# A change to a kernel

A Trainium2 kernel in Tile. Each change is traced through the code before it is run; then its result is given, and at the end why.

## The inputs

From the reference program:

~~~python
D_MODEL = 1024
BATCH = 1
SEQ = 128
DEPTH = 2
DEC_BATCH = 1
DEC_SEQ = 512
PAST_LEN = 128
GRID_W = 64
MIX_WIDTH = D_MODEL
A_WIDTH = MIX_WIDTH // 2
A_HEADS = 4
A_DV = A_WIDTH // A_HEADS
A_DK = A_DV
QK = A_HEADS * A_DK
CONV_K = 3
DELTA_CHUNK = 64
B_WIDTH = MIX_WIDTH // 4
B_GROUPS = 4
B_GC = B_WIDTH // B_GROUPS
SGU_CHUNK = 128
C_WIDTH = MIX_WIDTH - A_WIDTH - B_WIDTH
POOL_WINDOWS = (2, 4, 8, 16)
C_GC = C_WIDTH // len(POOL_WINDOWS)
IN_SPLITS = (QK, QK, A_WIDTH, A_WIDTH, 2 * A_HEADS, 2 * A_HEADS, B_WIDTH, B_WIDTH, C_WIDTH)
IN_COLS = sum(IN_SPLITS)
FF_HIDDEN = ((8 * D_MODEL // 3 + 255) // 256) * 256
N_MOD = 6
EPS = 1e-6
kernel_name = 'hybrid_delta_sgu_pool_dit_step'
_first_inputs = setup_inputs
_narrow_inputs = setup_inputs
~~~

The reference program's inputs, by name, type and shape:

~~~text
x_prompt: float32 [1, 128, 1024]
x_sample: float32 [1, 512, 1024]
state_delta: float32 [1, 2, 2, 4, 128, 128]
c: float32 [1, 1024]
c_ctx: float32 [1024]
w_in: float32 [2, 1024, 2832]
conv_w: float32 [2, 3, 1536]
a_log: float32 [2, 2, 4]
dt_bias: float32 [2, 2, 4]
delta_norm_g: float32 [2, 128]
sgu_norm_g: float32 [2, 256]
w_spatial: float32 [2, 4, 128, 128]
b_spatial: float32 [2, 4, 128]
w_pool: float32 [2, 4, 64, 64]
pool_scale: float32 [2, 256]
w_out: float32 [2, 1024, 1024]
norm1_g: float32 [2, 1024]
norm2_g: float32 [2, 1024]
w_mod: float32 [2, 1024, 6144]
b_mod: float32 [2, 6144]
w_gu: float32 [2, 1024, 5632]
w_down: float32 [2, 2816, 1024]
norm_f: float32 [1024]
~~~

## The kernel

This version passes the check below. Parts that the changes do not touch are left out, as marked.

~~~python
from contextlib import ExitStack
import numpy as np
import concourse.bass as bass
import concourse.tile as tile
from concourse import mybir
from concourse._compat import with_exitstack
F32 = mybir.dt.float32
F32R = mybir.dt.float32r
I32 = mybir.dt.int32
AF = mybir.ActivationFunctionType
ALU = mybir.AluOpType
AX = mybir.AxisListType
D = 1024
P = 128
NT = 640
NL = 512
KT = D // P
DEPTH = 2
NH = 4
FF = 2816
EPS = 1e-6
NCH = 5
HALF = NT // 2
XW = NT + 2
# ... lines 25 to 27 left out
POUT = 1
PUMPS = {'log0': (0, 0), 'k00': (0, 0), 'q00': (1, 2), 'sgu0': (1, 1), 'z0': (0, 1), 'v10': (1, 1), 'q10': (0, 0), 'v00': (1, 0), 'k10': (0, 1), 'pool0': (1, 0)}
ENG = {"gul11": "a", "kd10": "a", "conv_k01": "a", "conv_v10": "v", "gul00": "v", "mtc10": "v", "pumpmix0": "a", "kd11": "v", "gul01": "v", "mtc01": "a", "conv_q00": "v", "conv_v00": "v", "kd00": "a", "conv_q10": "a", "conv_k00": "v", "conv_q11": "a", "conv_v01": "a", "conv_v11": "a", "gul10": "a", "kn11": "a", "kn01": "a", "msb": "v", "pumpout0": "a", "dec01": "a", "conv_k11": "a", "dec00": "s", "pumpffn0": "a", "mtc11": "v", "mtc00": "a", "kd01": "a"}
# ... lines 31 to 36 stand in the diff
def host_constants():
    f = np.float32
    p = np.arange(P)
    cols = {}
    cols["ones"] = np.ones((P, P), f)
# ... lines 42 to 47 left out
    cols["ident"] = np.eye(P, dtype=f)
# ... lines 49 to 56 left out
    col = np.concatenate([np.sin(cl), np.cos(cl)], -1).astype(f)
# ... lines 58 to 60 left out
    for nm, seg in (("l", GRID_W), ("c", P)):
        for g, win in enumerate(POOL_WINDOWS):
            b = np.zeros((P, P), f)
            for t in range(P):
                s0, pos = t // seg * seg, t % seg
                lo = min(max(pos - win // 2, 0), seg)
# ... lines 67 to 74 left out
    return np.ascontiguousarray(np.concatenate(list(cols.values()), axis=1)), off
CONSTS, CO = host_constants()
@with_exitstack
def tile_hybrid_step(ctx: ExitStack, tc: tile.TileContext,
# ... lines 79 to 84 left out
    const = ctx.enter_context(tc.tile_pool(name="const", bufs=1))
    wp = ctx.enter_context(tc.tile_pool(name="wp", bufs=1))
    hhp = ctx.enter_context(tc.tile_pool(name="hhp", bufs=1))
    sm = ctx.enter_context(tc.tile_pool(name="sm", bufs=1))
    dram = ctx.enter_context(tc.tile_pool(name="dram", bufs=1, space=bass.MemoryType.DRAM))
    ps = ctx.enter_context(tc.tile_pool(name="ps", bufs=1, space=PSUM))
    mark = dbg or (lambda label: None)
    def acc():
        return ps.tile([P, 512], F32, tag="acc", name="acc", bufs=3)
    def dl():
        return ps.tile([P, 512], F32, tag="dl", name="dl", bufs=3)
    def md():
        return ps.tile([P, 512], F32, tag="md", name="md", bufs=2)
    def mm(o, l, r, st, sp, **kw):
        return nc.tensor.matmul(o, lhsT=l, rhs=r, start=st, stop=sp, **kw).ins
    recent = {}
    def tt(o, a, b, op):
        recent["v"] = nc.vector.tensor_tensor(o, a, b, op=op).ins
    def stt(o, a, s, b, op0, op1):
        recent["v"] = nc.vector.scalar_tensor_tensor(o, a, s, b, op0=op0, op1=op1).ins
    def ts(o, a, s1, s2, op0, op1=None):
        if op1 is None:
            recent["v"] = nc.vector.tensor_scalar(o, a, s1, None, op0=op0).ins
        else:
            recent["v"] = nc.vector.tensor_scalar(o, a, s1, s2, op0=op0, op1=op1).ins
# ... lines 110 to 117 left out
    def copy(key, o, i, default):
        if ENG.get(key, default) == "a":
            nc.scalar.copy(o, i)
        else:
            nc.vector.tensor_copy(o, i)
    def act(o, i, f, **kw):
        recent["a"] = nc.scalar.activation(o, i, f, **kw).ins
    class at:
        def __init__(self, key):
            self.n = PRI.get(key, 0)
        def __enter__(self):
            tc.cur_priority -= self.n
        def __exit__(self, *a):
            tc.cur_priority += self.n
    tc.cur_priority += 20000
    def behind(ins, prev):
        if prev is not None:
            tc.add_manual_dep(ins, prev.name, mybir.DependencyInfo(mybir.DependencyClass.NoSync,
                                                                   mybir.DependencyReason.DATA), reason="queue order")
# ... lines 137 to 141 left out
    def in_turn(key, ins):
        behind(ins, recent.get(key))
        recent[key] = ins
    ADD, MUL, SUB = ALU.add, ALU.mult, ALU.subtract
# ... lines 146 to 152 left out
    mod = const.tile([P, DEPTH, 2, 48], F32, name="mod")
    sc1 = const.tile([P, DEPTH, 2, 2, KT], F32, name="sc1")
    one1 = const.tile([P, 1], F32, name="one1")
    O_N1, O_N2, O_CW, O_DN = 16, 32, 48, 120
    bmod = prm2[:, 0:96].rearrange("p (l n) -> p l n", l=DEPTH)
    O_PS, O_SG = 96, 100
    NCST = CO["ident"][0]
    cst = const.tile([P, NCST], F32, name="cst")
    def C(k):
        o, n = CO[k]
        return cst[:, o:o + n]
    ones = C("ones")
# ... lines 165 to 171 stand in the diff
        og = (O_N1 if which == 0 else O_N2) + 8 * l
        for s in range(2):
            stt(sc1[:, l, which, s, k0:k1], mod[:, l, s, o + k0:o + k1], 1.0, prm1[:, og + k0:og + k1], ADD, MUL)
    SIXTHS = [(0, 2), (0, 4), (0, 3), (0, 5), (1, 1), (1, 0), (1, 2), (1, 4), (1, 3), (1, 5)]
    steps = [(l, w * D + c0, k) for l, w in SIXTHS for c0 in (0, 512) for k in range(KT)]
    ps_ = {"i": 0, "j": 0, "ma": None, "wm": {}, "due": None, "at": "mix0"}
    def mod_sums(l, c0, ma):
        t0 = c0 // P
        if ps_["at"] != "ffn0":
            for s in range(2):
                pt = md()
# ... lines 183 to 190 left out
        for s in range(2):
            pt = md()
            nc.vector.transpose(pt, ma[:, s])
            nc.vector.tensor_reduce(ms[:, s], pt.rearrange("p (c n) -> p c n", n=32), op=ADD, axis=AX.X)
        pt = md()
# ... lines 196 to 201 left out
        if c0 in (D + 512, 4 * D + 512):
            mod_scale(l, 0 if c0 < 2 * D else 1)
    def pump(n=1):
        with at("pump"):
            pump_(n)
    def pump_(n):
        for _ in range(n):
# ... lines 209 to 235 left out
    def pump_to(l, w):
        n = 2 * KT * (SIXTHS.index((l, w)) + 1)
        while ps_["i"] < n:
            pump()
        if ps_["i"] == n and ps_["due"] is not None:
            mod_sums(*ps_["due"])
            ps_["due"] = None
    def wload(parts, kn, n):
        w32 = wp.tile([P, 1024], F32, tag="w32", name="w32", bufs=W32)
        v = w32[:, 0:kn * n].rearrange("p (k n) -> p k n", k=kn)
        for ap, k0, kk in parts:
            with at("load"):
                in_turn("w", nc.sync.dma_start(v[:, k0:k0 + kk, :], ap.rearrange("(k p) n -> p k n", p=P)).ins)
        return v
    def wsplit(v):
        with at("split"):
            return wsplit_(v)
    def wsplit_(v):
        kn, n = v.shape[1:]
        wh = wp.tile([P, 1024], F32R, tag="wH", name="wh", bufs=WHL)
        wl = wp.tile([P, 1024], F32R, tag="wL", name="wl", bufs=WHL)
# ... lines 257 to 262 left out
        wh, wl = (t[:, 0:m].rearrange("p (k n) -> p k n", k=kn) for t in (wh, wl))
# ... lines 264 to 269 left out
    def wblock(parts, kn, n):
        return wsplit(wload(parts, kn, n))
    def hht(name):
        return hhp.tile([P, XW], F32R, tag="hh", name=name, bufs=16)
    def mm3(o, wh, wl, hi, lo, first, last, **kw):
        a = mm(o, wh, hi, first, False, **kw)
        mm(o, wh, lo, False, False, **kw)
        return a, mm(o, wl, hi, False, last, **kw)
    def mmk(o, wb, k, xk, sl):
        hi, lo = xk
        if len(wb) == 1:
            a = mm(o, wb[0][k], hi[:, sl], k == 0, False)
            return a, mm(o, wb[0][k], lo[:, sl], False, k == KT - 1)
        return mm3(o, wb[0][k], wb[1][k], hi[:, sl], lo[:, sl], k == 0, k == KT - 1)
    def gemm_xs(wb, xs, evac, pumps=(1, 1), done=None):
        for half in range(2):
# ... lines 286 to 294 left out
                bt = sm.tile([P, 2], F32, tag="bt", name="bt", bufs=6)[0:o.shape[0], :]
# ... lines 296 to 300 left out
    def gemm_act(wb, ks, xs, evac, n=1):
        wh, wl = wb
        for half in range(2):
            sl = slice(half * HALF, half * HALF + HALF)
            o = acc()[:, 0:HALF]
            for i, k in enumerate(ks):
                hi, lo = xs[i]
                mm3(o, wh[k], wl[k], hi[:, sl], lo[:, sl], i == 0, i == len(ks) - 1)
            evac(o, half)
            pump(n)
    def rsqrt(y, a, t):
        yi = y.bitcast(I32)
        ts(yi, a.bitcast(I32), 1, None, ALU.logical_shift_right)
        ts(yi, yi, -1, 0x5f3759df, MUL, ADD)
        for _ in range(3):
            stt(t, y, -0.5, a, MUL, MUL)
            tt(t, t, y, MUL)
            stt(y, t, 1.5, y, ADD, MUL)
    class Norm:
        def __init__(self, l, which):
            self.l, self.which, self.xs, self.n = l, which, [None] * KT, 0
            self.ss = sm.tile([P, NT], F32, tag="ss", name="ss", bufs=1)
        def shift(self, k):
            l = self.l
            hi, lo = self.xs[k]
            sh = (0 if self.which == 0 else 24) + k
            nc.gpsimd.tensor_copy(hi[:, 0:2], mod[:, l, :, sh])
            nc.gpsimd.tensor_tensor(lo[:, 0:2], mod[:, l, :, sh], hi[:, 0:2], op=SUB)
        def add(self, k, xk, sq, shift=True):
            l, which = self.l, self.which
            hi, lo = hht("xhi"), hht("xlo")
            for a, b, s in FULL:
                col = sc1[:, l, which, s, k:k + 1]
                act(hi[:, 2 + a:2 + b], xk[:, a:b], AF.Copy, scale=col)
                stt(lo[:, 2 + a:2 + b], xk[:, a:b], col, hi[:, 2 + a:2 + b], MUL, SUB)
            self.xs[k] = (hi, lo)
            if shift:
                self.shift(k)
            if sq is not None:
                self.square(k, xk, sq)
# ... lines 341 to 347 left out
        def rstd(self, after=None):
            st = sm.tile([P, 3, NCH], F32, tag="st", name="st", bufs=2)
# ... lines 350 to 358 left out
        def finish(self, after=None):
            r = self.rstd(after)
            rst = sm.tile([P, NT], F32, tag="rst", name="rst", bufs=1)
            tt(self.ss.rearrange("p (c n) -> p c n", c=NCH), ident.unsqueeze(1).to_broadcast([P, NCH, P]),
               r.unsqueeze(2).to_broadcast([P, NCH, P]), MUL)
            for q0, q1 in ((0, 512), (512, NT)):
                pd = dl()
                mm(pd[:, 0:q1 - q0], ones, self.ss[:, q0:q1], True, True)
                nc.scalar.copy(rst[:, q0:q1], pd[:, 0:q1 - q0])
            return rst
    def resid(l, gate, n, xk):
        def f(o, half):
            for a, b, s in SEG[half]:
                stt(xk[:, a:b], o[:, a - half * HALF:b - half * HALF],
                    mod[:, l, s, gate + n:gate + n + 1], xk[:, a:b], MUL, ADD)
        return f
    wsp = tc.alloc_tile_pool(name="wsh", bufs=1, side="right")
    with tc.tile_pool(name="xin", bufs=1) as xp:
# ... lines 377 to 401 left out
        def first_w(pool, j, c0, kp=KT):
# ... lines 403 to 408 left out
        def first_mod(ws, c0, pool=None):
            with at("first"):
                first_mod_(ws, c0, pool)
        def first_mod_(ws, c0, pool):
# ... lines 413 to 418 left out
            pt = md()
# ... lines 420 to 426 left out
        for ch in range(NCH):
            xn = xp.tile([P, D], F32, name=f"xn{ch}")
            nc.sync.dma_start(xn, x_sample[0, ch * P:(ch + 1) * P, :] if ch < 4 else x_prompt[0])
            xns.append(xn)
        wsc = [first_w(xp, 0, D)]
        k0b = wblock([(w_in[0, :, C_K:C_K + P], 0, KT)], KT, P)
        wsc.append(first_w(xp, 1, D + 512))
        k1w = wload([(w_in[0, :, C_K + P:C_K + 2 * P], 0, KT)], KT, P)
        lgw = wm_tile()[:, 0:128].rearrange("p (k n) -> p k n", k=KT)
        nc.sync.dma_start(lgw, w_in[0, :, C_L:C_L + 16].rearrange("(k p) n -> p k n", p=P))
        lgb = wsplit(lgw)
        q0w = wload([(w_in[0, :, C_Q:C_Q + P], 0, KT)], KT, P)
        wsh = [first_w(wsp, 0, 0), first_w(wsp, 1, 512, KT - WM + 1)]
        for i, k in enumerate(("ident", "NID", "V0", "V1")):
# ... lines 441 to 449 stand in the diff
        pv = pos[:, o:o + 288].rearrange("p (k c) -> p k c", c=72)
        v = "p k (r w) -> p k r w"
        for ch in range(NCH):
            for kh in range(2):
                pt = dl()
                for j in range(4):
                    k = 4 * kh + j
                    nc.tensor.transpose(pt[:, j * P:(j + 1) * P], xns[ch][:, k * P:(k + 1) * P], ident)
                pt = pt.rearrange("p (k n) -> p k n", k=4)
                dst = xall[:, 4 * kh:4 * kh + 4, ch * P:(ch + 1) * P]
                if ch == 4:
                    nc.scalar.copy(dst, pt)
# ... lines 462 to 480 left out
        sb = sm.tile([P, NT], F32, tag="rst", name="sb", bufs=1)
# ... lines 482 to 484 left out
                sq = xp.tile([P, NT], F32, tag="sq", name="sq", bufs=1)
# ... lines 486 to 504 left out
    for l in range(DEPTH):
        xs = nrm.xs
        with ExitStack() as es:
            pa_, pb_ = (es.enter_context(tc.tile_pool(name=f"{t}{l}", bufs=1, reuse_waits="tile")) for t in ("ma", "mb"))
# ... lines 509 to 511 left out
            if l == 0:
                def stay(t, bufs=1):
                    return pb_.tile([P, NT], F32R, tag=t, name=f"e{t}", bufs=bufs)
                keep = {"k": [stay("vn0"), stay("vn1"), stay("dT", 2), stay("dT", 2)], "q": [stay(f"on{i}") for i in range(4)]}
                def kept(w, t, c0):
                    kn, n = w.shape[1:]
                    blocks = ([], [])
                    while len(blocks[0]) < kn:
# ... lines 520 to 522 left out
                        th, tl = (keep[t][j][:, c:c + m * n].rearrange("p (k n) -> p k n", n=n) for j in (i, 2 + i))
# ... lines 524 to 530 left out
                split = recent["v"]
                early = {C_L: (lgb, acc()[0:32, 0:HALF]), C_K: (k0b, acc()[:, 0:HALF]),
                         C_K + P: (k1b, acc()[:, 0:HALF]), C_Q: (q0b, dl()[:, 0:HALF])}
                for cs in ((C_L, C_K), (C_K + P, C_Q)):
                    for k in range(KT):
                        for c0 in cs:
                            mmk(early[c0][1], early[c0][0], k, xs[k], slice(HALF + 2, XW))
                with at("rst"):
                    rst = nrm.finish(split)
                for j in range(2):
                    first_mod(wsh[j], 512 * j)
                for k in range(KT):
# ... lines 543 to 551 stand in the diff
                return (pb_ if tag == "dT" else pa_).tile([P, NT if tag == "dT" else 512], F32, tag=tag, name=name, bufs={"dT": 2, "bw": 2, "spp": 1}[tag])
            def big(name):
                return (pc_ if name in ("qT2", "qT3", "vn2", "vn3") else pb_).tile([P, NT], F32, tag=name, name=name, bufs=1)
# ... lines 555 to 557 left out
            zs = vn[1:2] + qT[0:2] + vn[0:1]
            on = [big(f"on{h}") for h in range(NH)]
            kn = [big(f"kn{h}") for h in range(NH)]
            lt = pb_.tile([P, NCH, 16], F32, name="lt")
            g40 = pb_.tile([P, 40], F32, name="g40")
# ... lines 563 to 566 left out
            def wcol(c0, n):
                return wblock([(w_in[l, :, c0:c0 + n], 0, KT)], KT, n)
            mark(f"logit{l}")
            lgT = cwt("lgT", "raw")
            def ev_log(o, half, bt):
                sl = slice(half * HALF, half * HALF + HALF)
# ... lines 573 to 673 left out
                so = pb_.tile([P, 10], F32, tag="sq", name="sq", bufs=1)
# ... lines 675 to 955 left out
            def ev_act(dst, f):
                def g(o, half, bt):
                    sl = slice(half * HALF, half * HALF + HALF)
                    tt(dst[:, sl], o, rst[:, sl], MUL)
                    for a, b, s in SEG[half]:
                        act(dst[:, a:b], dst[:, a:b], f, bias=bt[:, s:s + 1])
                return g
# ... lines 963 to 968 left out
            yb = [None] * 4
            pl = {"free": []}
            def mixt():
                fr = pl["free"]
                if not fr:
                    for tag in ("MT", "QK"):
                        t = pc_.tile([P, 4, NT], F32R, tag=tag, name=f"mix{tag}", bufs=1)
                        fr += [t[:, i, :] for i in range(4)]
                    for tag in ("Z", "ZT", "SI", "S16", "qT2", "qT3", "vn2", "vn3"):
                        fr.append(pc_.tile([P, NT], F32R, tag=tag, name=f"mix{tag}", bufs=1))
                return fr.pop(0)
            def pool():
# ... lines 981 to 987 stand in the diff
                o0 = CO["Bl0"][0]
                for i in range(2):
# ... lines 990 to 994 left out
                for g in range(4):
                    rows = slice(64 * (g % 2), 64 * (g % 2) + 64)
                    nc.gpsimd.dma_start(bsp[rows, g // 2, :], b_spatial[l, g].partition_broadcast(64))
                    nc.gpsimd.dma_start(wpl[rows, g // 2, rows], w_pool[l, g])
                dT = [sgt("dT", "dT") for _ in range(2)]
                for gp in range(2):
                    for q0, q1 in ((0, 4), (4, 5)):
                        pd = md()
                        for cch in range(q0, q1):
# ... lines 1004 to 1009 left out
                        nc.scalar.copy(dT[gp][:, q0 * P:q1 * P], pd[:, 0:(q1 - q0) * P])
                pl["dT"], pl["wpl"], pl["bsp"] = dT, wpl, bsp
            def branches():
                dT, wpl, bsp = pl["dT"], pl["wpl"], pl["bsp"]
# ... lines 1014 to 1020 stand in the diff
                for i in range(3):
                    w = 512 if i < 2 else 256
                    sq = cwt("vsq", "cv")
                    act(sq[:, 0:w], vg[i][:, 0:w], AF.Square)
                    nc.vector.tensor_reduce(so[:, 0, 8 * i:8 * i + w // 64], sq[:, 0:w].rearrange("p (g n) -> p g n", n=64),
                                            op=ADD, axis=AX.X)
                ts(so[:, 1], so[:, 0], 1.0 / 64, EPS, MUL, ADD)
                rsqrt(so[:, 0], so[:, 1], so[:, 2])
                for i in range(3):
                    w = 512 if i < 2 else 256
                    v3 = vg[i][:, 0:w].rearrange("p (g n) -> p g n", n=64)
                    tt(v3, v3, so[:, 0, 8 * i:8 * i + w // 64].unsqueeze(2).to_broadcast([P, w // 64, 64]), MUL)
# ... lines 1033 to 1035 left out
                pt = md()
                for g in range(NH):
                    nc.tensor.transpose(pt[:, g * P:(g + 1) * P], wn[:, g * P:(g + 1) * P], ident)
# ... lines 1039 to 1045 stand in the diff
                        pd = md()
                        for cch in range(q0, q1):
                            for gg in range(2):
# ... lines 1049 to 1052 left out
                        n = q1 - q0
                        sl = slice(q0 * P, q1 * P)
                        stt(yy[:, sl].rearrange("p (c t) -> p c t", c=n), pd[:, 0:n * P].rearrange("p (c t) -> p c t", c=n),
                            prm2[:, O_SG + 2 * l + gp:O_SG + 2 * l + gp + 1],
                            bsp[:, gp, :].unsqueeze(1).to_broadcast([P, n, P]), MUL, ADD)
# ... lines 1058 to 1064 stand in the diff
                    nc.scalar.copy(hi[:, 0:NT], kT[gp])
                    tt(lo[:, 0:NT], kT[gp], hi[:, 0:NT], SUB)
                    yb[gp] = (hi, lo)
                    hi, lo = mixt(), mixt()
                    for half in range(2):
                        sl = slice(half * HALF, half * HALF + HALF)
                        pd = md()
                        mm(pd[:, 0:HALF], wpl[:, gp, :], dT[gp][:, sl], True, True)
                        col = prm2[:, O_PS + 2 * l + gp:O_PS + 2 * l + gp + 1]
                        act(hi[:, sl], pd[:, 0:HALF], AF.Copy, scale=col)
                        stt(lo[:, sl], pd[:, 0:HALF], col, hi[:, sl], MUL, SUB)
# ... lines 1076 to 1109 left out
            with at(f"pool{l}"):
                pool()
            mark(f"chain1{l}")
            with at(f"chain1{l}"):
                chain(1)
            with at(f"br{l}"):
                branches()
            mark(f"opost0{l}")
            with at(f"opost0{l}"):
                opost(0)
            mark(f"opost1{l}")
# ... lines 1121 to 1244 stand in the diff
_OUTS = [((1, 128, 1024), "float32"), ((1, 512, 1024), "float32"), ((1, 2, 2, 4, 128, 128), "float32")]
def kernel(**inputs):
# ... lines 1247 to 1256 left out
    for name, a in arrays.items():
        args.append(nc.dram_tensor(name, a.shape, _mybir.dt.from_np(a.dtype), kind="ExternalInput").ap())
    for i, (shape, dtype) in enumerate(_OUTS):
        dt = _mybir.dt.from_np(_np.dtype(dtype))
        args.append(nc.dram_tensor(f"out_{i}_dram", shape, dt, kind="ExternalOutput").ap())
# ... lines 1262 to 1265 left out
~~~

## The check

Each version is built for the chip and then run in the instruction-level simulator with its race detector on. The run must end, and the outputs must be finite and agree with the reference within bounds. A version can fail by a data race, a semaphore race, a deadlock, NaN or inf, wrong values, a read of memory that it has not written, or a refusal by the build. The simulator fills memory that was never written with NaN and refuses most reads of bytes that still belong to an earlier tile. Tile gives a tile its slot at its first write; tiles of one tag take their slots in the order in which the code first writes them, while other ready work may be reordered; a deadlock over slots is found when the kernel is built.

## Change 1, to the kernel above

~~~diff
--- before.py
+++ after.py
@@ -31,6 +31,10 @@
 GW, NB = 3, 2
 PRI = {"first": 1000, "rst": 80, "inverse10": 2000, "queries11": -230, "po": 240, "opost00": 180, "chain00": -220, "keys00": 530, "values00": -420, "br0": 200, "prep01": -170, "split": 70, "opost10": -30, "prep10": 430, "values11": 220, "chain11": 1000, "chain10": 10, "inverse01": 420, "keys10": 200, "evac": -10, "opost11": 50, "chain01": -300, "keys11": -100, "queries10": 130, "kept": -1000, "conv": -70, "br1": 10, "add": -100, "opost01": 100, "prep00": 50, "inverse11": -10, "values10": -30}
 W32, WM, WHL = 2, 3, 2
+PIECES, NPL = (4, 4, 4, 4, 4, 2), (4, 3)
+NACT, NFT, NS = 4, 5, 3
+PPL, PDN, DPUMP = 2, 1, ((0, 1), (0, 0))
+NEED = {"P2": ("g",), "P1": (), "P5": ("S1",), "P6": ("S2",), "P7": ("S3",), "P4": ("u2",), "P3": ("S4",)}
 C_Q, C_K, C_V, C_Z, C_L, C_U, C_VB, C_PP = 0, 512, 1024, 1536, 2048, 2064, 2320, 2576
 SEG = {0: [(0, 320, 0)], 1: [(320, 512, 0), (512, 640, 1)]}
 FULL = [(0, NL, 0), (NL, NT, 1)]
@@ -165,7 +169,6 @@
     rr = {k: const.tile([P, P], F32R, name=f"r_{k}") for k in ("V0", "V1", "NID", "ident")}
     ident = rr["ident"].bitcast(F32)
     quarters = const.tile([P, 32], F32, name="quarters")
-    selr = const.tile([P, 15, P], F32R, name="selr")
     xd = [dram.tile([P, NT], F32, name=f"xd{k}") for k in range(KT)]
     def mod_scale(l, which, k0=0, k1=KT):
         o = 8 if which == 0 else 32
@@ -441,9 +444,6 @@
             nc.vector.tensor_copy(rr[k], ng[:, i * P:(i + 1) * P])
         mark("xload")
         nrm = Norm(0, 0)
-        for j in range(15):
-            nc.gpsimd.tensor_copy(selr[:, j, :].rearrange("p (b i) -> p b i", i=16),
-                                  ident.rearrange("p (b i) -> p b i", i=16)[:, :, j:j + 1].to_broadcast([P, 8, 16]))
         xall = xp.tile([P, KT, NT], F32, name="xall")
         xks = [xall[:, k, :] for k in range(KT)]
         o = CO["row0"][0] - O0
@@ -543,9 +543,13 @@
                     nrm.shift(k)
                 wsp.release()
             pc_ = es.enter_context(tc.tile_pool(name=f"mc{l}", bufs=1, reuse_waits="tile"))
+            selr = pb_.tile([P, 15, P], F32R, name="selr")
+            for j in range(15):
+                nc.gpsimd.tensor_copy(selr[:, j, :].rearrange("p (b i) -> p b i", i=16),
+                                      ident.rearrange("p (b i) -> p b i", i=16)[:, :, j:j + 1].to_broadcast([P, 8, 16]))
             def gemm_in(c0, n, evac, key):
                 wb, done = early.pop(c0, None) or (wcol(c0, n), None)
-                gemm_xs(wb, xs, evac, PUMPS.get(f"{key}{l}", (0, 1)), done)
+                gemm_xs(wb, xs, evac, PUMPS.get(f"{key}{l}", DPUMP[l]), done)
             def cwt(name, tag):
                 return pa_.tile([P, 644], F32, tag=tag, name=name, bufs={"raw": 2, "cv": 1}[tag])
             def sgt(name, tag):
@@ -981,7 +985,7 @@
                 mark(f"pool{l}")
                 pT = on[2:4]
                 for i in range(2):
-                    gemm_xs(wcol(C_PP + i * P, P), xs, ev_act(pT[i], AF.Identity), PUMPS.get(f"pool{l}", (0, 1)))
+                    gemm_xs(wcol(C_PP + i * P, P), xs, ev_act(pT[i], AF.Identity), PUMPS.get(f"pool{l}", DPUMP[l]))
                 pn = zs[1:4]
                 to_nat(pT, lambda cch: pn[cch // 2][:, (cch % 2) * 256:(cch % 2) * 256 + 256])
                 bnd = [sgt("bnd", "bw") for _ in range(2)]
@@ -1014,7 +1018,7 @@
                 mark(f"sgu{l}")
                 vT = kT[0:2]
                 for i in range(2):
-                    gemm_xs(wcol(C_VB + i * P, P), xs, ev_act(vT[i], AF.Gelu_apprx_tanh), PUMPS.get(f"sgu{l}", (0, 1)))
+                    gemm_xs(wcol(C_VB + i * P, P), xs, ev_act(vT[i], AF.Gelu_apprx_tanh), PUMPS.get(f"sgu{l}", DPUMP[l]))
                 vg = qT[0:2] + vn[0:1]
                 to_nat(vT, lambda cch: vg[cch // 2][:, (cch % 2) * 256:(cch % 2) * 256 + 256])
                 so = pb_.tile([P, 3, 20], F32, tag="so", name="so2", bufs=1)
@@ -1039,7 +1043,7 @@
                 nc.scalar.copy(wsT[:, 0:512], pt)
                 uT = kT[0:2]
                 for i in range(2):
-                    gemm_xs(wcol(C_U + i * P, P), xs, ev_act(uT[i], AF.Gelu_apprx_tanh), PUMPS.get(f"sgu{l}", (0, 1)))
+                    gemm_xs(wcol(C_U + i * P, P), xs, ev_act(uT[i], AF.Gelu_apprx_tanh), PUMPS.get(f"sgu{l}", DPUMP[l]))
                 for gp in range(2):
                     yy = cwt("yy", "cv")[:, 0:NT]
                     for q0, q1 in ((0, 4), (4, 5)):
@@ -1058,7 +1062,7 @@
                     tt(uT[gp], yy, uT[gp], MUL)
                 mark(f"z{l}")
                 for h in range(NH):
-                    gemm_xs(wcol(C_Z + h * P, P), xs, ev_act(zs[h], AF.Silu), PUMPS.get(f"z{l}", (0, 1)))
+                    gemm_xs(wcol(C_Z + h * P, P), xs, ev_act(zs[h], AF.Silu), PUMPS.get(f"z{l}", DPUMP[l]))
                 mark(f"ymix{l}")
                 for gp in range(2):
                     hi, lo = mixt(), mixt()
@@ -1121,124 +1125,358 @@
             with at(f"opost1{l}"):
                 opost(1)
         mark(f"out{l}")
-        with tc.tile_pool(name=f"fx{l}", bufs=1, reuse_waits="tile") as xpool, tc.tile_pool(name=f"ft{l}", bufs=1, reuse_waits="tile") as ftp, tc.tile_pool(name=f"ff{l}", bufs=1, reuse_waits="tile") as fp:
+        with ExitStack() as fs:
+            xpool, acp, ftp = (fs.enter_context(tc.tile_pool(name=f"{t}{l}", bufs=1, reuse_waits="tile")) for t in ("fx", "fa", "ft"))
             x = [xpool.tile([P, NT], F32, name=f"x{k}") for k in range(KT)]
             for n in range(KT):
                 nc.scalar.dma_start(x[n], xd[n])
             def ft(name):
-                return ftp.tile([P, NT], F32, tag="ft", name=name, bufs=4)
+                return ftp.tile([P, HALF], F32, tag="ft", name=name, bufs=NFT)
             ps_["at"] = f"out{l}"
             pump_to(l, 2)
             pump_to(l, 4)
-            nrm = Norm(l, 1)
+            ss = sm.tile([P, NT], F32, tag="ss", name="ss", bufs=1)
+            st = sm.tile([P, 3, NCH], F32, tag="st", name="st", bufs=2)
+            PARTS = ((0, 384, ((0, 384, 0),)), (384, NT, ((384, 512, 0), (512, NT, 1))))
+            rsts = [None, None]
+            def out_part(n, wb, q):
+                t0, t1, segs = PARTS[q]
+                o = acc()[:, 0:t1 - t0]
+                wh, wl = wb
+                for i in range(8):
+                    hi, lo = (yb + ya)[i]
+                    a, b = mm3(o, wh[i], wl[i], hi[:, t0:t1], lo[:, t0:t1], i == 0, i == 7)
+                    if i == 0:
+                        behind(a, recent.get("g"))
+                recent["g"] = b
+                for a, b, s in segs:
+                    stt(x[n][:, a:b], o[:, a - t0:b - t0], mod[:, l, s, 16 + n:17 + n], x[n][:, a:b], MUL, ADD)
+                if n == 0:
+                    act(ss[:, t0:t1], x[n][:, t0:t1], AF.Square)
+                else:
+                    sq = xpool.tile([P, 384], F32, tag="sq", name="sq", bufs=2)[:, 0:t1 - t0]
+                    act(sq, x[n][:, t0:t1], AF.Square)
+                    if n < KT - 2:
+                        nc.gpsimd.tensor_tensor(ss[:, t0:t1], ss[:, t0:t1], sq, op=ADD)
+                    else:
+                        tt(ss[:, t0:t1], ss[:, t0:t1], sq, ADD)
+            def stats(q):
+                t0, t1, _ = PARTS[q]
+                c0, c1 = t0 // P, t1 // P
+                pc = md()
+                for ch in range(c0, c1):
+                    mm(pc[:, ch:ch + 1], ss[:, ch * P:(ch + 1) * P], ones[:, 0:1], True, True)
+                ts(st[:, 1, c0:c1], pc[:, c0:c1], 1.0 / D, EPS, MUL, ADD)
+                rsqrt(st[:, 0, c0:c1], st[:, 1, c0:c1], st[:, 2, c0:c1])
+                sv = ss[:, t0:t1]
+                tt(sv.rearrange("p (c n) -> p c n", n=P), ident.unsqueeze(1).to_broadcast([P, c1 - c0, P]),
+                   st[:, 0, c0:c1].unsqueeze(2).to_broadcast([P, c1 - c0, P]), MUL)
+                pd = dl()
+                mm(pd[:, 0:t1 - t0], ones, sv, True, True)
+                rsts[q] = pd
             for n in range(KT):
                 cs = slice(n * P, (n + 1) * P)
                 wb = wblock([(w_out[l, 4 * P:8 * P, cs], 0, 4), (w_out[l, 0:4 * P, cs], 4, 4)], 8, P)
-                gemm_act(wb, range(8), yb + ya, resid(l, 16, n, x[n]), POUT)
-                nrm.add(n, x[n], ft("sq"), shift=False)
-            pump_to(l, 3)
-            for n in range(KT):
-                nrm.shift(n)
-            rst = nrm.finish()
-            xs2 = nrm.xs
+                if n < KT - 2:
+                    for q in range(2):
+                        out_part(n, wb, q)
+                        pump(POUT)
+                elif n == KT - 2:
+                    out_part(n, wb, 0)
+                    pump(POUT)
+                    wbp = wb
+                else:
+                    out_part(n, wb, 0)
+                    pump(POUT)
+                    pump_to(l, 3)
+                    with at("stats"):
+                        stats(0)
+                    out_part(n - 1, wbp, 1)
+                    pump(POUT)
+                    out_part(n, wb, 1)
+                    pump(POUT)
             mark(f"ffn{l}")
             ps_["at"] = f"ffn{l}"
-            pieces = (8, 8, 6)
+            with at("stats"):
+                stats(1)
+            tpool = fs.enter_context(tc.tile_pool(name=f"tq{l}", bufs=1, reuse_waits="tile"))
+            scoped = ExitStack()
+            hp = scoped.enter_context(tc.tile_pool(name=f"hv{l}", bufs=1, reuse_waits="tile"))
+            h = [hp.tile([P, NT], F32, name=f"h{k}") for k in range(KT)]
+            hs = [(hht("hhi"), hht("hlo")) for k in range(KT)]
+            for q in range(2):
+                t0, t1, segs = PARTS[q]
+                for k in range(KT):
+                    hi, lo = hs[k]
+                    sl = slice(t0, t1)
+                    tt(h[k][:, sl], x[k][:, sl], rsts[q][:, 0:t1 - t0], MUL)
+                    for a, b, s in segs:
+                        act(h[k][:, a:b], h[k][:, a:b], AF.Identity, scale=sc1[:, l, 1, s, k:k + 1],
+                            bias=mod[:, l, s, 24 + k:25 + k])
+                    nc.scalar.copy(hi[:, sl], h[k][:, sl])
+                    tt(lo[:, sl], h[k][:, sl], hi[:, sl], SUB)
+            def t_sums(k):
+                a, b = h[k], h[k + 4]
+                f, g = slice(0, HALF), slice(HALF, NT)
+                with at("tsums"):
+                    tt(a[:, f], a[:, g], a[:, f], SUB)
+                    tt(a[:, g], b[:, g], a[:, g], SUB)
+                    tt(b[:, g], b[:, g], a[:, f], SUB)
+                    tt(b[:, f], b[:, f], b[:, g], SUB)
+                    r = []
+                    for t, nm in ((a, "ta"), (b, "tb")):
+                        hi, lo = (tpool.tile([P, NT], F32R, name=f"{nm}{c}{k}") for c in "hl")
+                        nc.scalar.copy(hi, t)
+                        tt(lo, t, hi, SUB)
+                        r.append((hi, lo))
+                return r
+            def pair():
+                return tuple(acp.tile([P, NT], F32R, tag="ac", name=f"a{c}", bufs=2 * NACT) for c in "hl")
+            def acts_out(a, hi, lo, sl):
+                nc.scalar.copy(hi[:, sl], a)
+                tt(lo[:, sl], a, hi[:, sl], SUB)
+            def gu(j):
+                return [(w_gu[l, :, c:c + P], 0, KT) for c in (j * P, FF + j * P)]
+            def unit_plain(j):
+                hi, lo = pair()
+                wbs = [wblock([p_], KT, P) for p_ in gu(j)]
+                for q in range(2):
+                    t0, t1, _ = PARTS[q]
+                    sl = slice(t0, t1)
+                    os_ = [acc()[:, 0:t1 - t0] for _ in range(2)]
+                    first = last = None
+                    for k in range(KT):
+                        for o, wb in zip(os_, wbs):
+                            a, last = mmk(o, wb, k, hs[k], sl)
+                            first = first or a
+                    behind(first, recent.get("g"))
+                    recent["g"] = last
+                    with at("evac"):
+                        ga = xpool.tile([P, 384], F32, tag="sq", name="ga", bufs=2)[:, 0:t1 - t0]
+                        act(ga, os_[0], AF.Silu)
+                        tt(ga, os_[1], ga, MUL)
+                        acts_out(ga, hi, lo, sl)
+                    pump(PPL)
+                return hi, lo
+            class Unit:
+                def __init__(self, j, W):
+                    self.j, self.W = j, W
+                def load(self):
+                    (g, u) = gu(self.j)
+                    self.g = wload([g], KT, P)
+                    w = self.W.tile([P, 1024], F32, tag="wu", name="wu", bufs=2).rearrange("p (k n) -> p k n", k=KT)
+                    with at("load"):
+                        in_turn("w", nc.sync.dma_start(w, u[0].rearrange("(k p) n -> p k n", p=P)).ins)
+                    self.u = w
+                def gsplit(self):
+                    self.gb = wsplit(self.g)
+                def split(self, w):
+                    hi, lo = (self.W.tile([P, 4, P], F32R, tag=f"s{c}", name=f"s{c}", bufs=NS) for c in "hl")
+                    nc.scalar.copy(hi, w)
+                    tt(lo, w, hi, SUB)
+                    return [[t[:, k, :] for k in range(4)] for t in (hi, lo)]
+                def sm(self, a, b, op):
+                    s = self.W.tile([P, 4, P], F32, tag="sv", name="sv", bufs=2)
+                    tt(s, a, b, op)
+                    return s
+                def prep(self, which):
+                    g1, g2, u1, u2 = self.g[:, 0:4], self.g[:, 4:8], self.u[:, 0:4], self.u[:, 4:8]
+                    with at("split"):
+                        if which == "g":
+                            self.gsplit()
+                        elif which == "u2":
+                            self.bu = self.split(u2)
+                        elif which == "S1":
+                            self.s1 = self.sm(u1, u2, ADD)
+                            self.b1 = self.split(self.s1)
+                        elif which == "S2":
+                            self.s2 = self.sm(self.s1, g1, SUB)
+                            self.b2 = self.split(self.s2)
+                        elif which == "S3":
+                            self.b3 = self.split(self.sm(g1, u1, SUB))
+                        elif which == "S4":
+                            tt(self.s2, g2, self.s2, SUB)
+                            self.b4 = self.split(self.s2)
+                def prod(self, o, wb, xs_, sl, st_):
+                    wh, wl = wb
+                    for k in range(4):
+                        hi, lo = xs_[k]
+                        a, b = mm3(o, wh[k], wl[k], hi[:, sl], lo[:, sl], st_ and k == 0, k == 3)
+                        if k == 0:
+                            behind(a, recent.get("g"))
+                    recent["g"] = b
+                def go(self, which):
+                    f, g = slice(0, HALF), slice(HALF, NT)
+                    Ta, Tb = [t[0] for t in T], [t[1] for t in T]
+                    if which == "P2":
+                        self.o2 = acc()[:, 0:HALF]
+                        self.prod(self.o2, [b[4:8] for b in self.gb], hs[4:8], f, True)
+                        with at("evac"):
+                            self.ga = ft("ga")
+                            nc.scalar.copy(self.ga, self.o2)
+                    elif which == "P1":
+                        self.o1 = acc()[:, 0:HALF]
+                        self.prod(self.o1, [b[0:4] for b in self.gb], hs[0:4], f, True)
+                        self.acts = pair()
+                        with at("evac"):
+                            tt(self.ga, self.o1, self.ga, ADD)
+                            act(self.ga, self.ga, AF.Silu)
+                    elif which == "P5":
+                        self.o3 = dl()[:, 0:HALF]
+                        self.prod(self.o3, self.b1, Ta, f, True)
+                        with at("evac"):
+                            self.ub = ft("ub")
+                            nc.scalar.copy(self.ub, self.o3)
+                    elif which == "P6":
+                        self.prod(self.o1, self.b2, Tb, g, False)
+                        with at("evac"):
+                            self.gb_ = ft("gb")
+                            nc.scalar.copy(self.gb_, self.o1)
+                    elif which == "P7":
+                        self.prod(self.o1, self.b3, Ta, g, False)
+                        with at("evac"):
+                            tt(self.ub, self.o1, self.ub, ADD)
+                    elif which == "P4":
+                        self.prod(self.o1, self.bu, Tb, f, False)
+                        with at("evac"):
+                            tt(self.ga, self.o1, self.ga, MUL)
+                            acts_out(self.ga, *self.acts, f)
+                    elif which == "P3":
+                        self.prod(self.o3, self.b4, hs[4:8], g, False)
+                        with at("evac"):
+                            tt(self.gb_, self.gb_, self.o3, ADD)
+                            act(self.gb_, self.gb_, AF.Silu)
+                            tt(self.ub, self.ub, self.gb_, MUL)
+                            acts_out(self.ub, *self.acts, g)
+            def down(fn, acts, n, wb):
+                wh, wl = wb
+                os_ = [acc()[:, 0:HALF] for _ in range(2)]
+                order = [(q, i) for q in range(2) for i in range(fn)]
+                if n == 0:
+                    order = [(q, i) for q in range(2) for i in range(fn - 1)] + [(0, fn - 1), (1, fn - 1)]
+                for q, i in order:
+                    sl = slice(q * HALF, q * HALF + HALF)
+                    hi, lo = acts[i]
+                    a, b = mm3(os_[q], wh[i], wl[i], hi[:, sl], lo[:, sl], i == 0, i == fn - 1)
+                    if (q, i) == order[0]:
+                        behind(a, recent.get("g"))
+                    if i == fn - 1:
+                        with at("resid"):
+                            resid(l, 40, n, x[n])(os_[q], q)
+                        pump(PDN)
+                recent["g"] = b
+            npl = NPL[l]
+            T, W, acts, downs, units = [], None, {}, {}, {}
+            def unit_go(j, which):
+                if j not in units:
+                    units[j] = Unit(j, W)
+                    units[j].load()
+                for w_ in NEED[which]:
+                    units[j].prep(w_)
+                units[j].go(which)
             f0 = 0
-            for pi_, fn in enumerate(pieces):
-                acts = []
-                for j in range(f0, f0 + fn):
-                    ga = ft("ga")
-                    hi = fp.tile([P, NT], F32R, tag="ah", name="ah", bufs=10)
-                    lo = fp.tile([P, NT], F32R, tag="al", name="al", bufs=10)
-                    gemm_xs(wblock([(w_gu[l, :, j * P:(j + 1) * P], 0, KT)], KT, P), xs2, ev_act(ga, AF.Silu))
-                    def evu(o, half, bt):
-                        sl = slice(half * HALF, half * HALF + HALF)
-                        up = fp.tile([P, HALF], F32, tag="up", name="up", bufs=3)
-                        tt(up, o, rst[:, sl], MUL)
-                        for a, b, s in SEG[half]:
-                            stt(ga[:, a:b], up[:, a - half * HALF:b - half * HALF], bt[:, s:s + 1], ga[:, a:b], ADD, MUL)
-                        nc.scalar.copy(hi[:, sl], ga[:, sl])
-                        tt(lo[:, sl], ga[:, sl], hi[:, sl], SUB)
-                    gemm_xs(wblock([(w_gu[l, :, FF + j * P:FF + (j + 1) * P], 0, KT)], KT, P), xs2, evu)
-                    acts.append((hi, lo))
-                last = pi_ == len(pieces) - 1
+            for pi_, fn in enumerate(PIECES):
+                js = list(range(f0, f0 + fn))
+                final = pi_ == len(PIECES) - 1
+                for j in js:
+                    if j >= npl:
+                        continue
+                    acts[j] = unit_plain(j)
+                    if j >= npl - 2:
+                        for _ in range(2):
+                            T.append(t_sums(len(T)))
+                js_ = [j for j in js if j >= npl]
+                if js_ and W is None:
+                    scoped.close()
+                    W = scoped.enter_context(tc.tile_pool(name=f"fw{l}", bufs=1, reuse_waits="tile"))
+                for i, j in enumerate(js_):
+                    nx = js_[i + 1] if i + 1 < len(js_) else None
+                    if i == 0:
+                        unit_go(j, "P2")
+                        unit_go(j, "P1")
+                    unit_go(j, "P5")
+                    unit_go(j, "P6")
+                    if nx:
+                        unit_go(nx, "P2")
+                    unit_go(j, "P7")
+                    if nx:
+                        unit_go(nx, "P1")
+                    for w_ in ("P4", "P3") if nx else ("P3", "P4"):
+                        unit_go(j, w_)
+                    acts[j] = units.pop(j).acts
                 pump_to(l, 5)
-                if last and l + 1 < DEPTH:
+                if final and l + 1 == DEPTH:
+                    break
+                if final:
                     pump_to(l + 1, 1)
                     pump_to(l + 1, 0)
                     nrm = Norm(l + 1, 0)
-                elif last:
-                    mark("final")
-                    nfb = fp.tile([P, D], F32, name="nfb")
-                    nc.gpsimd.dma_start(nfb, norm_f.partition_broadcast(P))
-                    y = fp.tile([P, NCH, D], F32, name="y")
-                    sy = fp.tile([P, NCH, KT], F32, name="sy")
-                    wd = []
-                    def wkeep(n):
-                        src = w_down[l, f0 * P:(f0 + fn) * P, n * P:(n + 1) * P]
-                        if n < 2:
-                            return wblock([(src, 0, fn)], fn, P)
-                        w32 = wp.tile([P, 1024], F32, tag="w32", name="w32", bufs=W32)
-                        nc.sync.dma_start(w32[:, 0:fn * P].rearrange("p (k n) -> p k n", k=fn),
-                                          src.rearrange("(k p) n -> p k n", p=P))
-                        th, tl = hht("dh"), hht("dl")
-                        j = (n - 2) % 3
-                        if j == 0:
-                            wd_x[:] = [fp.tile([P, NT], F32R, tag=t, name=t, bufs=10) for t in ("ah", "al")]
-                        m = 5 * P
-                        xh, xl = (t[:, j * P:(j + 1) * P] for t in wd_x)
-                        nc.scalar.copy(th[:, 0:m], w32[:, 0:m])
-                        nc.scalar.copy(xh, w32[:, m:m + P])
-                        tt(tl[:, 0:m], w32[:, 0:m], th[:, 0:m], SUB)
-                        tt(xl, w32[:, m:m + P], xh, SUB)
-                        return ([t[:, i * P:(i + 1) * P] for i in range(5)] + [x_] for t, x_ in ((th, xh), (tl, xl)))
-                    wd_x = []
-                    for q0, q1 in ((0, 3), (3, NCH)):
-                        for n in range(KT):
-                            cs = slice(n * P, (n + 1) * P)
-                            if q0 == 0:
-                                wd.append(tuple(wkeep(n)))
-                            wh, wl = wd[n]
-                            o = acc()
-                            for i in range(fn):
-                                hi, lo = acts[i]
-                                mm3(o[:, 0:(q1 - q0) * P], wh[i], wl[i], hi[:, q0 * P:q1 * P],
-                                    lo[:, q0 * P:q1 * P], i == 0, i == fn - 1)
-                            for a, b, s in ((q0, min(q1, 4), 0), (4, q1, 1)):
-                                if a < b:
-                                    stt(x[n][:, a * P:b * P], o[:, (a - q0) * P:(b - q0) * P],
-                                        mod[:, l, s, 40 + n:41 + n], x[n][:, a * P:b * P], MUL, ADD)
-                            pt = dl()
-                            for ch in range(q0, q1):
-                                nc.tensor.transpose(pt[:, (ch - q0) * P:(ch - q0 + 1) * P], x[n][:, ch * P:(ch + 1) * P], ident)
-                            for ch in range(q0, q1):
-                                sq = ft("sq")
-                                act(sq[:, 0:P], pt[:, (ch - q0) * P:(ch - q0 + 1) * P], AF.Square, accum_out=sy[:, ch, n:n + 1])
-                            tt(y[:, q0:q1, cs], pt[:, 0:(q1 - q0) * P].rearrange("p (c n) -> p c n", n=P),
-                               nfb[:, cs].unsqueeze(1).to_broadcast([P, q1 - q0, P]), MUL)
-                        st = sm.tile([P, 3, NCH], F32, tag="st", name="st", bufs=2)
-                        r = st[:, 0, q0:q1]
-                        nc.vector.tensor_reduce(st[:, 1, q0:q1], sy[:, q0:q1], op=ADD, axis=AX.X)
-                        ts(st[:, 1, q0:q1], st[:, 1, q0:q1], 1.0 / D, EPS, MUL, ADD)
-                        rsqrt(r, st[:, 1, q0:q1], st[:, 2, q0:q1])
-                        for ch in range(q0, q1):
-                            col = st[:, 0, ch:ch + 1]
-                            if ch % 2:
-                                ts(y[:, ch], y[:, ch], col, None, MUL)
-                            else:
-                                act(y[:, ch], y[:, ch], AF.Copy, scale=col)
-                            (nc.gpsimd if q0 == 0 else nc.sync).dma_start(y_sample[0, ch * P:(ch + 1) * P, :] if ch < 4 else y_prompt[0], y[:, ch])
-                    break
                 for n in range(KT):
                     wb = wblock([(w_down[l, f0 * P:(f0 + fn) * P, n * P:(n + 1) * P], 0, fn)], fn, P)
-                    gemm_act(wb, range(fn), acts, resid(l, 40, n, x[n]))
-                    if last:
-                        nrm.add(n, x[n], ft("sq"))
+                    down(fn, [acts[j] for j in js], n, wb)
+                    if final:
+                        nrm.add(n, x[n], xpool.tile([P, NT], F32, tag="sqn", name="sqn", bufs=1))
                         nc.scalar.dma_start(xd[n], x[n])
                 f0 += fn
             if l + 1 < DEPTH:
                 rst = nrm.finish()
+                scoped.close()
+                continue
+            mark("final")
+            scoped.close()
+            fp = fs.enter_context(tc.tile_pool(name=f"ff{l}", bufs=1, reuse_waits="tile"))
+            nfb = fp.tile([P, D], F32, name="nfb")
+            nc.gpsimd.dma_start(nfb, norm_f.partition_broadcast(P))
+            y = fp.tile([P, NCH, D], F32, name="y")
+            sy = fp.tile([P, NCH, KT], F32, name="sy")
+            wd = []
+            def wkeep(n):
+                src = w_down[l, f0 * P:(f0 + fn) * P, n * P:(n + 1) * P]
+                if n < 2:
+                    return wblock([(src, 0, fn)], fn, P)
+                w32 = wp.tile([P, 1024], F32, tag="w32", name="w32", bufs=W32)
+                nc.sync.dma_start(w32[:, 0:fn * P].rearrange("p (k n) -> p k n", k=fn),
+                                  src.rearrange("(k p) n -> p k n", p=P))
+                th, tl = hht("dh"), hht("dl")
+                m = fn * P
+                nc.scalar.copy(th[:, 0:m], w32[:, 0:m])
+                tt(tl[:, 0:m], w32[:, 0:m], th[:, 0:m], SUB)
+                return ([t[:, i * P:(i + 1) * P] for i in range(fn)] for t in (th, tl))
+            for q0, q1 in ((0, 3), (3, NCH)):
+                for n in range(KT):
+                    cs = slice(n * P, (n + 1) * P)
+                    if q0 == 0:
+                        wd.append(tuple(wkeep(n)))
+                    wh, wl = wd[n]
+                    o = acc()
+                    for i in range(fn):
+                        hi, lo = acts[i]
+                        mm3(o[:, 0:(q1 - q0) * P], wh[i], wl[i], hi[:, q0 * P:q1 * P],
+                            lo[:, q0 * P:q1 * P], i == 0, i == fn - 1)
+                    for a, b, s in ((q0, min(q1, 4), 0), (4, q1, 1)):
+                        if a < b:
+                            stt(x[n][:, a * P:b * P], o[:, (a - q0) * P:(b - q0) * P],
+                                mod[:, l, s, 40 + n:41 + n], x[n][:, a * P:b * P], MUL, ADD)
+                    pt = dl()
+                    for ch in range(q0, q1):
+                        nc.tensor.transpose(pt[:, (ch - q0) * P:(ch - q0 + 1) * P], x[n][:, ch * P:(ch + 1) * P], ident)
+                    for ch in range(q0, q1):
+                        sq = ft("sq")
+                        act(sq[:, 0:P], pt[:, (ch - q0) * P:(ch - q0 + 1) * P], AF.Square, accum_out=sy[:, ch, n:n + 1])
+                    tt(y[:, q0:q1, cs], pt[:, 0:(q1 - q0) * P].rearrange("p (c n) -> p c n", n=P),
+                       nfb[:, cs].unsqueeze(1).to_broadcast([P, q1 - q0, P]), MUL)
+                st = sm.tile([P, 3, NCH], F32, tag="st", name="st", bufs=2)
+                r = st[:, 0, q0:q1]
+                nc.vector.tensor_reduce(st[:, 1, q0:q1], sy[:, q0:q1], op=ADD, axis=AX.X)
+                ts(st[:, 1, q0:q1], st[:, 1, q0:q1], 1.0 / D, EPS, MUL, ADD)
+                rsqrt(r, st[:, 1, q0:q1], st[:, 2, q0:q1])
+                for ch in range(q0, q1):
+                    col = st[:, 0, ch:ch + 1]
+                    if ch % 2:
+                        ts(y[:, ch], y[:, ch], col, None, MUL)
+                    else:
+                        act(y[:, ch], y[:, ch], AF.Copy, scale=col)
+                    (nc.gpsimd if q0 == 0 else nc.sync).dma_start(y_sample[0, ch * P:(ch + 1) * P, :] if ch < 4 else y_prompt[0], y[:, ch])
 _INS = ["x_prompt", "x_sample", "state_delta", "c", "c_ctx", "w_in", "conv_w", "a_log", "dt_bias",
         "delta_norm_g", "sgu_norm_g", "w_spatial", "b_spatial", "w_pool", "pool_scale", "w_out",
         "norm1_g", "norm2_g", "w_mod", "b_mod", "w_gu", "w_down", "norm_f"]
~~~

### Trace

1. The hunks in order.
   - Constants: `PIECES`, `NPL`, `NACT`, `NFT`, `NS`, `PPL`, `PDN`, `DPUMP`, `NEED`.
   - `selr` leaves pool `const` and is rebuilt per layer in `pb_`, after `pc_` opens, by 15 GpSimd copies.
   - The pump defaults become `DPUMP[l]`.
   - Output projection: token parts 0:384 and 384:640, accumulated into `ss`; `stats` uses `md` and `dl`.
   - FFN input: `h` (pool `hv`), `hs` (tag `hh`, 16 tiles), sums `T` in `tq`, activations in tag `ac` with `bufs=2 * NACT`.
   - `Unit`: seven products in `acc` and `dl` banks, with weights in tags `w32`, `wH`, `wL`, `wu`, `sh`, `sl`, `sv`.
   - `down`, the new piece loop and the dict `acts`.
   - Layer 1's ending moves out of the loop and opens pool `ff1`.

2. `selr`. Does its new place precede its readers? `ident` is filled before the layer loop, and the copies stand before `gemm_in` is defined in each layer. They read and write SBUF, which GpSimd may do. The reading lines are left out; Tile orders any later reader of the tile by access. Each j fills its own `selr[:, j, :]`, so all 15 rows are written.

3. Output parts. Part 0 is 384 fp32 columns and part 1 is 256; both fit one 512-column bank. n=0 writes `ss[:, t0:t1]` with a Square, and n=1..7 add to it, so no `ss` byte is read before it is written. For n=6 the second part is deferred as `wbp`; at n=7 the block `wb` takes the second of `WHL` = 2 slots. Part 1 of n=6 then precedes part 1 of n=7. `stats(0)` runs after part 0 of n=7, so chunks 0..2 are complete; `stats(1)` covers chunks 3 and 4. The open `rsts` hold two of three `dl` slots. This closes.

4. Are the seven products correct? With halves X1 = `h[k]`, X2 = `h[k+4]`, `t_sums` gives `a[f]` = X1g−X1f, `a[g]` = X2g−X1g, `b[g]` = X2g−(X1g−X1f), and `b[f]` = X2f−`b[g]`.
   - P1+P2 is the gate on tokens f.
   - `o1` then gains P6; `gb_` copies P1+P6.
   - After P7, `ub` = P1+P6+P7+P5, the up half on tokens g.
   - After P4 (sign already turned in `b[f]`), `o1` is the up half on tokens f.
   - `o3` = P5+P3, so `gb_+o3` is the gate on tokens g.
   
   These are the Winograd identities. The `hs` tiles were rounded from `h` beforehand, and only `h` is overwritten in place.

5. Can a later product lose its partial sum? P6, P7 and P4 pass `st_` False on `o1`. The Trainium skill's PSUM page says a matmul without `first_mm` adds where the written bit is set, and a `first_mm` in that bank clears it. `o1` has its own bank while live, and the hardware allows a synchronised read in mid-group. Live `acc` tiles at the peak: `o1` of j, `o2` of the next unit, `o1` of the next: three of three. The count of `acc` banks closes.

6. Slots inside a unit. `w32` holds `self.g` until S4; the next unit's `g` is the second of two, and the third comes after this unit's P3. `wu`: two units, likewise. `sv`: s1, s2, then S3 takes s1's slot after S2 used it; the next s1 comes after P5 of the next unit, past S4 of this one. No cycle here.

7. `scoped` and the pieces. 4+4+4+4+4+2 = 22 = FF/128. Layer 0 has plain units 0..3 and makes T at j=2,3; layer 1 has plain units 0..2 and makes T at j=1,2. `scoped.close()` frees `h` once, then `fw` opens in the same stack. `t_sums` for all four k precedes that in both layers.

8. Now the slots of tag `ac`: `bufs=2 * NACT` = 8, that is four hi/lo pairs. Layer 0, piece 0: units 0..3 take all four. `down(fn, [acts[j] for j in js], n, wb)` is their last reader, and units 4..7 come after it. The last piece, 20 and 21, is read as `acts[20]`, `acts[21]`. Layer 0 closes.

9. Layer 1 up to the last piece goes the same way through `down`. At the last piece `js` = [20, 21], `f0` = 20, `fn` = 2 and `final` breaks out before `down`. Which activations does the ending read? It has
   `for i in range(fn):` / `hi, lo = acts[i]`.
   In the old code `acts` was a fresh list per piece, so index 0 was the piece's first block. It is now a dict written by `acts[j] = unit_plain(j)` and `acts[j] = units.pop(j).acts`, keyed by the global block. No printed line between the `break` and this loop rebinds it, and the hunk is printed whole there. So i = 0, 1 name the pairs of units 0 and 1, while the weights `w_down[l, f0 * P:(f0 + fn) * P, ...]` are rows of blocks 20 and 21.

10. What follows for the slots? Tile's release of a tile depends on all its accessors, and these matmuls are accessors of the four tiles of units 0 and 1. Two pairs therefore stay occupied until the kernel's last stage. Pieces after the first have two pairs left, namely those of units 2 and 3 once piece 0's `down` has read them. Piece 1: units 4 and 5 take them. Unit 6 first writes its pair in `acts_out` and needs a slot. Pairs 4 and 5 are freed only after piece 1's `down`, whose matmuls read unit 6's and 7's pairs too. Pairs 0 and 1 are freed only by the ending, which comes after every piece: its `stt` updates `x[n]` after all `down` residuals, and its accesses to `x[n]` are ordered behind them. Every candidate slot waits on unit 6 itself.

11. Could reordering free a slot? The ending's matmuls might run early, as they need only pairs 0 and 1 and the last weights. But their result `o` takes an `acc` bank in code order and 16 such groups exist against three banks, each freed by an `stt` on `x[n]`, which waits for the earlier `down` into `x[n]`. That closes the escape.

12. Weighing. The arithmetic and unit slots hold. The stale key in `acts[i]` is certain on every schedule. If the build somehow allowed it, the values would be wrong, since blocks 20 and 21 would be multiplied by activations 0 and 1; but the slot cycle in tag `ac` is met first, when the kernel is built. The forecast is a slot deadlock in layer 1.

Verdict before the run: it deadlocks (chance of passing: 3 in 100).

### Result

The version deadlocked.

~~~text
DeadlockException: Deadlock detected!
Tile ah_16273 (needed by I-16436, InstTensorCopy from kernel.py::1236) is waiting for a slot of tag 'ac' of pool 'fa1' (bufs=8); all of that tag's slots are held by ah_15133, ah_15259, ah_16030, ah_16131, al_15134, al_15260, al_16031, al_16132.
Tile wh_16635 (needed by I-16637, InstTensorCopy from kernel.py::267) is waiting for a slot of tag 'wH' of pool 'wp' (bufs=2); all of that tag's slots are held by wh_16563, wh_16599.
Tile w32_16705 (needed by I-16706, InstDMACopy from kernel.py::251) is waiting for a slot of tag 'w32' (without tag= or offset=, a tile's tag is its name) of pool 'wp' (bufs=2); all of that tag's slots are held by w32_16633, w32_16669.
If the tiles on a line above must be live at the same time, raise bufs= for their tag or give some of them another tag.
  line 1500, in kernel: with _tile.TileContext(nc) as tc:
~~~

## Why change 1 failed

Another version passed the same check. Against the failing version:

~~~diff
--- before.py
+++ after.py
@@ -31,8 +31,8 @@
 GW, NB = 3, 2
 PRI = {"first": 1000, "rst": 80, "inverse10": 2000, "queries11": -230, "po": 240, "opost00": 180, "chain00": -220, "keys00": 530, "values00": -420, "br0": 200, "prep01": -170, "split": 70, "opost10": -30, "prep10": 430, "values11": 220, "chain11": 1000, "chain10": 10, "inverse01": 420, "keys10": 200, "evac": -10, "opost11": 50, "chain01": -300, "keys11": -100, "queries10": 130, "kept": -1000, "conv": -70, "br1": 10, "add": -100, "opost01": 100, "prep00": 50, "inverse11": -10, "values10": -30}
 W32, WM, WHL = 2, 3, 2
-PIECES, NPL = (4, 4, 4, 4, 4, 2), (4, 3)
-NACT, NFT, NS = 4, 5, 3
+PIECES, NPL = (4, 4, 4, 5, 5), (4, 3)
+NACT, NFT, NS = 5, 5, 3
 PPL, PDN, DPUMP = 2, 1, ((0, 1), (0, 0))
 NEED = {"P2": ("g",), "P1": (), "P5": ("S1",), "P6": ("S2",), "P7": ("S3",), "P4": ("u2",), "P3": ("S4",)}
 C_Q, C_K, C_V, C_Z, C_L, C_U, C_VB, C_PP = 0, 512, 1024, 1536, 2048, 2064, 2320, 2576
@@ -1297,11 +1297,11 @@
                         elif which == "S4":
                             tt(self.s2, g2, self.s2, SUB)
                             self.b4 = self.split(self.s2)
-                def prod(self, o, wb, xs_, sl, st_):
+                def prod(self, o, wb, xs_, sl, st_, end=False):
                     wh, wl = wb
                     for k in range(4):
                         hi, lo = xs_[k]
-                        a, b = mm3(o, wh[k], wl[k], hi[:, sl], lo[:, sl], st_ and k == 0, k == 3)
+                        a, b = mm3(o, wh[k], wl[k], hi[:, sl], lo[:, sl], st_ and k == 0, end and k == 3, skip_group_check=True)
                         if k == 0:
                             behind(a, recent.get("g"))
                     recent["g"] = b
@@ -1310,7 +1310,7 @@
                     Ta, Tb = [t[0] for t in T], [t[1] for t in T]
                     if which == "P2":
                         self.o2 = acc()[:, 0:HALF]
-                        self.prod(self.o2, [b[4:8] for b in self.gb], hs[4:8], f, True)
+                        self.prod(self.o2, [b[4:8] for b in self.gb], hs[4:8], f, True, True)
                         with at("evac"):
                             self.ga = ft("ga")
                             nc.scalar.copy(self.ga, self.o2)
@@ -1337,12 +1337,12 @@
                         with at("evac"):
                             tt(self.ub, self.o1, self.ub, ADD)
                     elif which == "P4":
-                        self.prod(self.o1, self.bu, Tb, f, False)
+                        self.prod(self.o1, self.bu, Tb, f, False, True)
                         with at("evac"):
                             tt(self.ga, self.o1, self.ga, MUL)
                             acts_out(self.ga, *self.acts, f)
                     elif which == "P3":
-                        self.prod(self.o3, self.b4, hs[4:8], g, False)
+                        self.prod(self.o3, self.b4, hs[4:8], g, False, True)
                         with at("evac"):
                             tt(self.gb_, self.gb_, self.o3, ADD)
                             act(self.gb_, self.gb_, AF.Silu)
@@ -1450,7 +1450,7 @@
                     wh, wl = wd[n]
                     o = acc()
                     for i in range(fn):
-                        hi, lo = acts[i]
+                        hi, lo = acts[js[i]]
                         mm3(o[:, 0:(q1 - q0) * P], wh[i], wl[i], hi[:, q0 * P:q1 * P],
                             lo[:, q0 * P:q1 * P], i == 0, i == fn - 1)
                     for a, b, s in ((q0, min(q1, 4), 0), (4, q1, 1)):
~~~

The message says `ah_16273` cannot get one of the 8 slots of tag `ac` in pool `fa1`, layer 1's activation pool.

The diff turns `acts` from a list made afresh per piece into one dict keyed by global block number. The ending still runs `for i in range(fn):` with `hi, lo = acts[i]`. After the `break`, `f0` is 20, `fn` is 2 and `js` is [20, 21], so the loop names units 0 and 1. The ending thereby becomes a late reader of their four tiles.

Eight slots make four hi/lo pairs. Units 0 and 1 keep two (likely `ah_15133`, `ah_15259` with their `al`). Units 2 and 3 free theirs after piece 0, and units 4 and 5 take them (likely `ah_16030`, `ah_16131`). Unit 6 finds none. Units 4 and 5 are released only after piece 1's `down`, which also needs units 6 and 7; units 0 and 1 only after the ending. The waits on `wH` and `w32` are likely later `down` weights queued behind it.

The deciding rule, that a slot returns only after all accessors of its tile, agrees with the message.

The repair's `hi, lo = acts[js[i]]` makes the ending read the last piece's own tiles, so earlier pairs are freed by their `down`. That is a cure: it also restores the right data. The passing version also has ten slots and pieces of 4, 4, 4, 5 and 5, but those alone would not do: with `acts[i]` and `fn` = 5 the ending would hold units 0 to 4, which are all five pairs, and unit 5 would find none.

On a chip. The build stops while the instructions are being ordered, so no program exists and nothing reaches a chip.

The trace in hindsight. The forecast was right. Steps 9 and 10 decided it: the stale key `acts[i]`, then two pairs kept for the ending and unit 6 without a slot. The message bears out the count: four `ah` and four `al` tiles held, in two early pairs and two later ones, with a fifth `ah` waiting. One clause of step 6 is false by the code: `unit_go` calls `prep` before `go`, so the next s1 is made before P5 of the next unit, not after it. It still comes past S4 of this unit, so the slot count of `sv` stands. Recounted: 4+4+4+4+4+2 = 22, 2 × 8 = 16 ending groups, four pairs from eight slots.

Step 2 rested in part on the left-out readers of `selr`. The result settles the slot cycle only; the arithmetic of step 4 and the PSUM groups of step 5 were not run in this version. The passing version also changes the stop flags of `prod` and adds `skip_group_check=True`, so it does not show that the groups as written here would have passed. The second fault of step 12, blocks 20 and 21 multiplied by activations 0 and 1, was not run either; the passing version does not have it, since its line reads `acts[js[i]]`.

To carry over. When a per-piece list becomes a dict with global keys, check every remaining index into it, including code after the loop. A stale key there both reads other data and keeps early tiles' slots occupied to the end.
